# A change to a kernel

A Trainium2 kernel in Tile for eight cores. Each change is traced through the code before it is run; then its result is given, and at the end why.

## The inputs

From the reference program:

~~~python
D_MODEL = 1024
BATCH = 1
SEQ = 2048
DEPTH = 1
N_HEADS = 16
HEAD_DIM = D_MODEL // N_HEADS
N_MIXERS = 2
CHUNK = 64
LEFT_CHUNKS = 8
BAND = (LEFT_CHUNKS + 1) * CHUNK
REL_CLIP = 128
N_REL = (CHUNK - 1) + REL_CLIP + 1
Q_BLOCK = 128
D_FF = int(math.ceil(D_MODEL * 8 / 3 / 256) * 256)
N_A_LAYERS = (DEPTH + N_MIXERS - 1) // N_MIXERS
RMS_EPS = 1e-6
kernel_name = "hybrid_chunkattn_stickbreak_trunk"
_drawn_inputs = setup_float32
def setup_float32(seed: int = 0) -> dict:
    key = jax.random.key(0)
    ks = jax.random.split(key, 12)
    d, f = D_MODEL, D_FF
    nrm = lambda k, shape, fan: jax.random.normal(k, shape, jnp.float32) * (fan ** -0.5)
    gain = lambda k: 1.0 + 0.02 * jax.random.normal(k, (DEPTH, d), jnp.float32)
    return {
        "x": jax.random.normal(ks[0], (BATCH, SEQ, d), jnp.float32),
        "g_pre_mix": gain(ks[1]),
        "g_post_mix": gain(ks[2]),
        "w_qkv": nrm(ks[3], (DEPTH, d, 3 * d), d),
        "w_o": nrm(ks[4], (DEPTH, d, d), d),
        "rel_bias": 0.5 * jax.random.normal(ks[5], (N_A_LAYERS, N_HEADS, N_REL), jnp.float32),
        "g_pre_ffn": gain(ks[6]),
        "g_post_ffn": gain(ks[7]),
        "w_gate": nrm(ks[8], (DEPTH, d, f), d),
        "w_up": nrm(ks[9], (DEPTH, d, f), d),
        "w_down": nrm(ks[10], (DEPTH, f, d), f),
    }
def setup_float32(seed=0):
    import zlib
    import numpy as np
    out = dict(_drawn_inputs(seed))
    spreads = {}
    factors = {'g_post_mix': 3.414, 'g_pre_ffn': 3.305, 'g_post_ffn': 4.957}
    for name, (base, spread) in spreads.items():
        noise = np.random.default_rng([zlib.crc32(name.encode()), seed]).standard_normal(out[name].shape)
        drawn = base * np.exp(spread * noise) if base else spread * noise
        out[name] = __import__('jax').numpy.asarray(drawn.astype(out[name].dtype))
    for name, factor in factors.items():
        out[name] = (out[name] * factor).astype(out[name].dtype)
    return out
def setup_inputs():
    return {k: jnp.asarray(v).astype(jnp.bfloat16) for k, v in setup_float32(0).items()}
~~~

## The kernel

This version passes the check below. Parts that the changes do not touch are left out, as marked.

~~~python
import numpy as np
import concourse.bass as bass
import concourse.tile as tile
from concourse import mybir
from concourse.libnrt import (
    PhysicalAddress,
    get_dma_mask_from_physical,
    logical_to_physical_core_id,
)
BF = mybir.dt.bfloat16
F32 = mybir.dt.float32
ACT = mybir.ActivationFunctionType
ALU = mybir.AluOpType
EPS = 1e-6
H = 16
FF = 2816
NF = 22
FORCE = 0
def input_shard_spec():
    return {"x": (None, ("core_a", "core_b", "hbm"), None)}
def _peer(arm, r):
    lg = arm.logical - arm.logical % 8 + r
    me = logical_to_physical_core_id(arm.logical, arm.node_id_4, trn_type="TRN2")
    phys = logical_to_physical_core_id(lg, arm.node_id_4, trn_type="TRN2")
    pa = PhysicalAddress.from_phys(phys)
    return dict(
        pid=pa.pnc,
        routing_id=pa.rid,
        dma_engine_mask=get_dma_mask_from_physical(me, phys),
    )
def _inc(arm, src):
    lg = arm.logical - arm.logical % 8 + src
    me = logical_to_physical_core_id(arm.logical, arm.node_id_4, trn_type="TRN2")
    phys = logical_to_physical_core_id(lg, arm.node_id_4, trn_type="TRN2")
    return bin(get_dma_mask_from_physical(phys, me)).count("1")
def kernel(tc, ins, outs):
# ... lines 37 to 39 left out
    GROUPS = [list(range(8))]
    POOL, SP = mybir.EngineType.Pool, mybir.EngineType.SP
    from contextlib import ExitStack
    es = ExitStack()
    with es:
        sb = es.enter_context(tc.sbuf_pool(name="sb", bufs=1))
        dr = es.enter_context(
            tc.tile_pool(name="dr", bufs=1, space=bass.MemoryType.DRAM)
        )
        ps = es.enter_context(tc.psum_pool(name="ps", bufs=1))
        def T(name, shape, dtype, offset):
            return sb.tile(shape, dtype, name=name, offset=offset)
        WK, WV, WQ, WO, GA, UP, REST = 0, 16384, 32768, 49152, 65536, 110592, 155648
        cur = [REST]
        def R(name, shape, dtype):
            n = int(np.prod(shape[1:])) * (2 if dtype == BF else 4)
            o = cur[0]
            cur[0] += (n + 31) // 32 * 32
            t = T(name, shape, dtype, o)
            return t
        wk = T("wk", [128, 8, 1024], BF, WK)
        wv = T("wv", [128, 8, 1024], BF, WV)
        wq = T("wq", [128, 8, 1024], BF, WQ)
        wo = T("wo", [128, 8, 1024], BF, WO)
        x_sb = R("x_sb", [128, 2, 1024], BF)
        act0_off = cur[0]
        cur[0] += 5632
        hT = T("hT", [128, 8, 256], BF, act0_off)
        x2 = [x_sb[:, i, :] for i in range(2)]
        gpm = R("gpm", [128, 1024], BF)
        qbd_off = cur[0]
        qbd = R("qbd", [128, 2, 8, 2, 128], BF)
        kt_own = R("kt_own", [128, 8, 256], BF)
# ... lines 73 to 76 left out
        eb = R("eb", [128, H, 2, 128], BF)
        ident = R("ident", [128, 128], BF)
        anti = R("anti", [128, 128], BF)
        gT = R("gT", [128, 16], F32)
# ... lines 81 to 86 left out
        def after(inst, *others):
            for o in others:
                tc.add_manual_dep(
                    inst.ins, o.ins.name,
                    mybir.DependencyInfo(mybir.DependencyClass.Sync, mybir.DependencyReason.DATA),
                    reason="bound the loads in flight",
                )
        def in_order(inst, other):
            tc.add_manual_dep(
                inst.ins, other.ins.name,
                mybir.DependencyInfo(mybir.DependencyClass.NoSync, mybir.DependencyReason.DATA),
                reason="issue the loads in this order",
            )
        stream = []
        def load(dst, src, ahead=4, behind=None):
            d = nc.sync.dma_start(out=dst, in_=src)
            if stream:
                in_order(d, stream[-1])
            if behind is None and len(stream) >= ahead:
                behind = stream[-ahead]
            if behind is not None:
                after(d, behind)
            stream.append(d)
            return d
        rb = T("rb", [H, 192], BF, GA)
        ext = T("ext", [H, 384], BF, GA + 512)
        nb = T("nb", [H, 1], F32, GA + 2048)
        graw = T("graw", [16, 128], BF, GA + 4096)
        x_v = x_d[0].rearrange("(t p) c -> p t c", p=128)
        wqkv_v = wqkv_d[0].rearrange("(k p) c -> p k c", p=128)
        nc.sync.dma_start(out=x_sb[:, 0, :], in_=x_v[:, 0, :])
        nc.scalar.dma_start(out=x_sb[:, 1, :], in_=x_v[:, 1, :])
        nc.sync.dma_start(
            out=graw[0:8, :], in_=ins["g_pre_mix"][0].rearrange("(a b) -> a b", b=128)
        )
        nc.scalar.dma_start(
            out=graw[8:16, :], in_=ins["g_pre_ffn"][0].rearrange("(a b) -> a b", b=128)
        )
        for k0 in range(0, 8, 2):
            load(wk[:, k0 : k0 + 2, :], wqkv_v[:, k0 : k0 + 2, 1024:2048], 99)
        nc.gpsimd.dma_start(out=rb[:], in_=ins["rel_bias"][0])
        warm = T("warm", [128, 128], BF, UP + 4096)
        nc.vector.memset(warm[:], 0.0)
        nc.vector.memset(mhalf, -0.5)
        nc.vector.memset(kt_halo[:], 0.0)
        nc.gpsimd.memset(ext[:], 1.0)
        wps = ps.tile([128, 128], F32, name="wps", tag="acc", bufs=2)
        for _ in range(23):
            nc.tensor.matmul(wps[:], lhsT=warm[:], rhs=warm[:], start=True, stop=True)
        nc.gpsimd.memset(anti[:], 0.0)
        nc.gpsimd.affine_select(
            out=anti[:], in_=anti[:], compare_op=ALU.not_equal, fill=1.0, base=-127,
            pattern=[[1, 128]], channel_multiplier=1,
        )
        nc.gpsimd.memset(ident[:], 0.0)
        nc.gpsimd.affine_select(
            out=ident[:], in_=ident[:], compare_op=ALU.not_equal, fill=1.0, base=0,
            pattern=[[-1, 128]], channel_multiplier=1,
        )
        nc.gpsimd.memset(v_halo[:, 1], 0.0)
        nstat = [0]
        rstd_last = []
        def st_col():
            c = nstat[0]
            nstat[0] += 1
            return stat[:, c : c + 1]
        def rstd_of(last, first=None):
            r, e = st_col(), st_col()
            if first is None:
                nc.gpsimd.tensor_scalar(e, last, EPS, None, ALU.add)
            else:
                f = st_col()
                nc.gpsimd.tensor_scalar(f, first, EPS, None, ALU.add)
                nc.gpsimd.tensor_tensor(e, last, f, ALU.add)
            rstd_last[:] = [nc.gpsimd.tensor_tensor(r, e, mhalf, ALU.pow)]
            return r
        sq = [T(f"sq{t}", [128, 1024], BF, UP + 2048 * t) for t in range(2)]
        dg = [T(f"dg{t}", [128, 128], F32, UP + 4608 + 512 * t) for t in range(2)]
        ones = T("ones", [128, 128], F32, UP + 5632)
        nc.vector.memset(ones[:], 1.0)
        ms = [st_col(), st_col()]
        nc.scalar.activation(sq[0][:], x_sb[:, 0, :], ACT.Square, scale=1.0 / 32, accum_out=ms[0])
        tps = {}
        for t in range(2):
            tt = ps.tile([128, 2, 4, 128], F32, name="tp", tag="st", bufs=2)
            for k0 in (0, 4):
                tps[t, k0] = tp = tt[:, k0 // 4]
                for k in range(4):
                    nc.tensor.matmul(
                        tp[:, k, :], lhsT=x_sb[:, t, (k0 + k) * 128 : (k0 + k + 1) * 128],
                        rhs=anti[:], start=True, stop=True,
                    )
            if t == 0:
                gps = ps.tile([128, 512], F32, name="gps", tag="o", bufs=2)
                nc.tensor.matmul(gps[:, 0:16], lhsT=graw[:], rhs=ident[0:16, 0:16], start=True, stop=True)
                nc.vector.tensor_copy(gT[:], gps[:, 0:16])
        for k in (0, 2):
            for t in range(2):
                dve_h = nc.vector.tensor_tensor(
                    hT[:, k : k + 2, t * 128 : (t + 1) * 128], tps[t, 0][:, k : k + 2],
                    gT[:, k : k + 2].unsqueeze(2).to_broadcast([128, 2, 128]), ALU.mult,
                )
        for t in range(2):
            for k in range(4):
                act_h = nc.scalar.activation(
                    hT[:, 4 + k, t * 128 : (t + 1) * 128], tps[t, 4][:, k], ACT.Copy,
                    scale=gT[:, 4 + k : 5 + k],
                )
        sq_1 = nc.vector.scalar_tensor_tensor(
            sq[1][:], x_sb[:, 1, :], 1.0 / 1024, x_sb[:, 1, :], ALU.mult, ALU.mult, accum_out=ms[1]
        )
        after(sq_1, dve_h)
# ... lines 199 to 203 left out
        ext_d = dr.tile([H, 384], BF, name="ext_d")
# ... lines 205 to 207 left out
        junk = T("junk", [H, 192], F32, GA + 9216)
        def count(v, lo, hi, c):
            o = junk if v.shape[0] == H else junkl
            nc.vector.scalar_tensor_tensor(o[:], v, lo, v, ALU.max, ALU.is_equal, accum_out=cnt[0 : v.shape[0], c : c + 1])
            nc.vector.scalar_tensor_tensor(o[:], v, hi, v, ALU.min, ALU.is_equal, accum_out=cnt[0 : v.shape[0], c + 1 : c + 2])
        one = st_col()
        nc.gpsimd.memset(one, 1.0)
        for k0 in range(0, 8, 2):
# ... lines 216 to 226 left out
        kacc = [ps.tile([128, 2, 256], F32, name="kacc", tag="acc", bufs=2)[:] for j in range(2)]
        kacc2 = ps.tile([128, 2, 2, 256], F32, name="kacc", tag="st", bufs=2)
        kacc += [kacc2[:, 0], kacc2[:, 1]]
        for k0 in range(0, 8, 2):
# ... lines 231 to 236 left out
        rps = ps.tile([128, 512], F32, name="rps", tag="o", bufs=2)
# ... lines 238 to 250 left out
        va = ps.tile([128, 2, 512], F32, name="va", tag="st", bufs=2)
        for n in range(2):
            vacc[0, n] = va[:, n]
            vacc[1, n] = ps.tile([128, 512], F32, name="va", tag="acc", bufs=2)[:]
        for k0 in range(0, 8, 2):
# ... lines 256 to 272 left out
        pieces = []
# ... lines 274 to 277 left out
        ) as cc:
            for arm in tc.SwitchCoreId([POOL], n=256):
                rank = arm.logical % 8
                if rank == 7:
                    cc.wait_entry_barrier(synchronizes=[kt_halo[:], v_halo[:]])
                for i, (own, _, slot) in enumerate(pieces):
                    for d in (1, 2):
# ... lines 285 to 288 left out
                for i, (_, _, slot) in enumerate(pieces):
                    inc = sum(_inc(arm, rank - d) for d in (1, 2) if rank - d >= 0)
                    if inc:
                        cc.wait_inc(
                            cc.sems[i], inc, acquire=[slot(0), slot(1)], expected_ns=(5000, 7000)[i]
                        )
        PB = [
# ... lines 296 to 298 left out
        OT = T("OT", [128, 8, 128], BF, WK + 12288)
# ... lines 300 to 304 left out
        def q_proj(m):
            qa = ps.tile([128, 512], F32, name="qa", tag="acc", bufs=2)
            for k in range(8):
                nc.tensor.matmul(
                    qa[:, 0:256], lhsT=wq[:, k, m * 128 : (m + 1) * 128], rhs=hT[:, k, :],
                    start=(k == 0), stop=(k == 7),
                )
            qv = qa[:, 0:256].rearrange("p (t q) -> p t q", q=128)[:, :, ::-1]
            rv = rbc[:].rearrange("p (t q) -> p t q", q=128)[:, :, ::-1]
            last = nc.vector.scalar_tensor_tensor(qbd[:, :, m, 0, :], qv, 0.125, rv, ALU.mult, ALU.mult)
            return last
        def kt_tile(i, m):
            if i < 4:
                return kt_halo[:, i // 2, m, (i % 2) * 128 : (i % 2 + 1) * 128]
            return kt_own[:, m, (i - 4) * 128 : (i - 3) * 128]
        def v_tile(i, h):
            if i < 4:
                return v_halo[:, i // 2, i % 2, h, :]
            return v_own[:, i - 4, h, :]
        npb = [0]
        pbuf = {}
        def scores(qt, m):
            pair = PB[npb[0] // 2 % 5]
            npb[0] += 1
            P = pbuf[qt, m] = pair[:, m % 2]
            half = [slice(0, 64), slice(64, 128)]
            s = ps.tile([128, 2, 4, 128], F32, name="s", tag="st", bufs=2)
# ... lines 332 to 342 left out
            s = ps.tile([128, 2, 4, 128], F32, name="s", tag="st", bufs=2)
# ... lines 344 to 353 left out
        def bias(qt, m, *behind):
            P = pbuf[qt, m]
            ebv = eb[:, 2 * m : 2 * m + 2, ::-1, :].rearrange("p h t q -> p t h q")
            after(nc.vector.tensor_tensor(P[:, 3:5], P[:, 3:5], ebv, ALU.mult), *behind)
        ops = {}
        on_done = {}
        def pv(qt, m):
            P = pbuf[qt, m]
            if m % 2 == 0:
                ops[qt] = ps.tile([128, 4, 65], F32, name="o", tag="acc" if qt and m >= 4 else "o", bufs=2)
# ... lines 364 to 378 left out
        def out_steps(qt, On, OT, mg, tag="acc", behind=None):
            for half in range(2):
                tp = ps.tile([128, 4, 128], BF, name="tpo", tag=tag, bufs=2)
# ... lines 382 to 387 left out
            for n in range(2):
                ma = ps.tile([128, 512], F32, name="ma", tag="acc", bufs=2)
# ... lines 390 to 417 left out
            nc.vector.tensor_scalar(h2[:], x2[qt], r2, None, ALU.mult)
        def out_proj(*args):
            for _ in out_steps(*args):
                pass
        def ffn_in(qt, tag="acc"):
            for half in range(2):
                tp2 = ps.tile([128, 4, 128], BF, name="tp2", tag=tag, bufs=2)
                for k in range(4):
                    nc.tensor.transpose(tp2[:, k, :], h2[:, (4 * half + k) * 128 : (4 * half + k + 1) * 128], ident[:])
                nc.vector.tensor_tensor(
                    h2T[qt][:, 4 * half : 4 * half + 4], tp2[:],
                    gT[:, 8 + 4 * half : 12 + 4 * half].unsqueeze(2).to_broadcast([128, 4, 128]), ALU.mult,
                )
        nth = [0]
        def ffn_up(rt, j):
            if j % 2:
                a = ps.tile([128, 2, 2, 128], F32, name="gu", tag="acc", bufs=2)
            else:
                a = ps.tile([128, 2, 2, 2, 128], F32, name="gu", tag="st", bufs=2)[:, 0]
            for gi, w in enumerate((wg, wu)):
                for c in range(2):
                    f = 2 * j + c
                    for k in range(8):
                        nc.tensor.matmul(
                            a[:, gi, c, :], lhsT=w[:, k, f * 128 : (f + 1) * 128], rhs=h2T[rt][:, k, :],
                            start=(k == 0), stop=(k == 7),
                        )
            t = th[nth[0] % 2]
            nth[0] += 1
            nc.scalar.activation(t[:], a[:, 0], ACT.Tanh, scale=0.5)
            nc.vector.scalar_tensor_tensor(t[:], t[:], 1.0, a[:, 0], ALU.add, ALU.mult)
            nc.vector.scalar_tensor_tensor(
                act[rt][:, 2 * j : 2 * j + 2, :], t[:], 0.5, a[:, 1], ALU.mult, ALU.mult
            )
        def with_true_max():
            for t in range(2):
                nc.sync.dma_start(out=x_sb[:, t, :], in_=x_v[:, t, :])
            a0 = act[0][:].rearrange("p a b -> p (a b)")
            a1 = act[1][:].rearrange("p a b -> p (a b)")
            fon = [a0[:, 0:1024], a0[:, 1024:2048]]
            P = a0[:, 2048:2688]
            PT = a1[:, 2048:2688].rearrange("p (t q) -> p t q", q=128)
            tab = a1[:, 0:2048].rearrange("p (h t k) -> p h t k", h=8, t=2)
            frb, fext = a0[0:H, 2048:2240], a0[0:H, 2240:2624]
            rbd = ins["rel_bias"][0]
            nc.sync.dma_start(out=frb, in_=rbd)
            nc.sync.dma_start(
                out=b191[:], in_=bass.AP(rbd.tensor, rbd.offset + 191, [[0, 128], [192, H]]),
                allow_slow_non_contiguous=True,
            )
            nc.vector.tensor_copy(fext[:, 64:256], frb)
            nc.vector.tensor_copy(fext[:, 0:64], frb[:, 0:1].to_broadcast([H, 64]))
            nc.vector.tensor_copy(fext[:, 256:384], frb[:, 191:192].to_broadcast([H, 128]))
            fext_d = dr.tile([H, 384], BF, name="fext_d")
            nc.sync.dma_start(out=fext_d[:], in_=fext)
            fd = fext_d[:]
            far = stat[:, nstat[0] : nstat[0] + H]
            nstat[0] += H
            nc.vector.tensor_copy(far, b191[:])
            absent = []
            for slot in range(2):
                c = st_col()
                nc.vector.tensor_scalar(c, v_halo[:, slot, 0, 0, 64:65], -1.0, 3e38, ALU.add, ALU.mult)
                absent.append(c)
            here = st_col()
            nc.vector.memset(here, 0.0)
            ma, mb = st_col(), st_col()
            for g in range(2):
                nc.sync.dma_start(
                    out=tab, in_=bass.AP(fd.tensor, fd.offset + 384 * 8 * g, [[1, 128], [384, 8], [1, 256]])
                )
                for qt in range(2):
                    for hh in range(8):
                        h = 8 * g + hh
                        m, a = h // 2, h % 2
                        sab = ps.tile([128, 2, 4, 128], F32, name="sab", tag="st", bufs=2)
                        sa, sc = sab[:, 0], sab[:, 1]
                        for t in range(5):
                            s_t = sa[:, t] if t < 4 else sc[:, 0]
                            nc.tensor.matmul(
                                s_t, lhsT=qbd[64 * a : 64 * a + 64, qt, m, 0, :],
                                rhs=kt_tile(qt + t, m)[64 * a : 64 * a + 64], start=True, stop=True
                            )
                        for t in range(5):
                            s_t = sa[:, t] if t < 4 else sc[:, 0]
                            mk = absent[(qt + t) // 2] if qt + t < 4 else here
                            if t < 3:
                                nc.vector.tensor_scalar(s_t, s_t, far[:, h : h + 1], mk, ALU.add, ALU.add)
                            else:
                                nc.vector.scalar_tensor_tensor(s_t, s_t, mk, tab[:, hh, 4 - t], ALU.add, ALU.add)
                        nc.vector.memset(sa[64:128, 0, 64:128], -3e38)
                        nc.vector.memset(sc[0:64, 0, 0:64], -3e38)
                        nc.vector.tensor_reduce(ma, sa.rearrange("p t k -> p (t k)"), mybir.AxisListType.X, ALU.max)
                        nc.vector.tensor_reduce(mb, sc[:, 0], mybir.AxisListType.X, ALU.max)
                        nc.vector.tensor_scalar(ma, ma, mb, -1.0, ALU.max, ALU.mult)
                        nc.scalar.activation(P[:, 0:512], sa.rearrange("p t k -> p (t k)"), ACT.Exp, bias=ma)
                        nc.scalar.activation(P[:, 512:640], sc[:, 0], ACT.Exp, bias=ma)
                        pt = ps.tile([128, 8, 128], BF, name="pt", tag="acc", bufs=2)
                        for t in range(5):
                            nc.tensor.transpose(pt[:, t], P[:, t * 128 : (t + 1) * 128], ident[:])
                        nc.vector.tensor_copy(PT, pt[:, 0:5])
                        o = ps.tile([128, 4, 65], F32, name="fo", tag="acc", bufs=2)
                        for t in range(5):
                            nc.tensor.matmul(
                                o[:, 0], lhsT=PT[:, t], rhs=v_tile(qt + t, h), start=(t == 0), stop=(t == 4)
                            )
                        lv = linv[qt][:, h : h + 1]
                        nc.vector.reciprocal(lv, o[:, 0, 64:65])
                        nc.vector.tensor_scalar(fon[qt][:, h * 64 : h * 64 + 64], o[:, 0, 0:64], lv, None, ALU.mult)
            for qt in range(2):
                out_proj(
                    qt, fon[qt], a1[:, 0:1024].rearrange("p (k q) -> p k q", q=128), a1[:, 1024:2048]
                )
                ffn_in(qt)
            for qt in range(2):
                for j in range(NF // 2):
                    ffn_up(qt, j)
        def wdt(f):
            return (wd_k[:, f] if f < 8 else wd_v[:, f - 8] if f < 16 else wd_q[:, f - 16])
        order = list(range(16, NF)) + list(range(8, 16)) + list(range(8))
        def down_mms(rt, n, ya):
            for i, f in enumerate(order):
                nc.tensor.matmul(
                    ya[:], lhsT=act[rt][:, f, :], rhs=wdt(f)[:, n * 512 : (n + 1) * 512],
                    start=(i == 0), stop=(i == NF - 1),
                )
        def ffn_down(rt, ya_done=None):
            parts = []
            for n in range(2):
                sl = slice(n * 512, (n + 1) * 512)
                if n == 0 and ya_done is not None:
                    ya = ya_done
                else:
                    ya = ps.tile([128, 512], F32, name="ya", tag="acc", bufs=2)
                    down_mms(rt, n, ya)
                c = st_col()
                nc.scalar.activation(junk3[:, sl], ya[:], ACT.Square, scale=1.0 / 32, accum_out=c)
                nc.vector.tensor_tensor(yg[:, sl], ya[:], gpf[:, sl], ALU.mult)
                parts.append(c)
            r = rstd_of(parts[1], parts[0])
            for n in range(2):
                sl = slice(n * 512, (n + 1) * 512)
                nc.vector.scalar_tensor_tensor(oo0[:, sl], yg[:, sl], r, x2[rt][:, sl], ALU.mult, ALU.add)
        ARMS = [POOL, SP]
        def gather_first(cc):
            out_v = out[0].rearrange("(r t p) c -> p r t c", t=2, p=128)
            for arm in tc.SwitchCoreId(ARMS, n=256):
                rank = arm.logical % 8
                if rank:
                    cc.remote_dma(recv0[:, rank], oo0[:], remote_sem=cc.sems[rank % 2], **_peer(arm, 0))
                else:
                    cc.wait_entry_barrier(synchronizes=[recv0[:, 1:]] + [g[:] for g in recv1])
                    nc.sync.dma_start(out=out_v[:, 0, 0], in_=oo0[:])
                    for first in (2, 1):
                        cc.wait_inc(
                            cc.sems[first % 2], sum(_inc(arm, s) for s in range(first, 8, 2)),
                            acquire=[recv0[:, first::2]],
                        )
                        for s in range(first, 8, 2):
                            nc.sync.dma_start(out=out_v[:, s, 0], in_=recv0[:, s])
        def down_pieces(cc):
            for w in (2, 4):
                step = 128 // w
                nc.vector.tensor_tensor(
                    pair[w][:].rearrange("p (a b) -> p a b", a=w),
                    ident[:, 0:step].unsqueeze(1).to_broadcast([128, w, step]),
                    ident[:, step : 2 * step].unsqueeze(1).to_broadcast([128, w, step]), ALU.add,
                )
                for i in range(2, w):
                    nc.vector.tensor_tensor(
                        pair[w][:].rearrange("p (a b) -> p a b", a=w), pair[w][:].rearrange("p (a b) -> p a b", a=w),
                        ident[:, i * step : (i + 1) * step].unsqueeze(1).to_broadcast([128, w, step]), ALU.add,
                    )
            rps2 = ps.tile([128, 512], F32, name="rps2", tag="o", bufs=2)
            def finish(i, w, ya):
                nw = 1024 // w
                c, e, r = (late[:, 3 * i + j : 3 * i + j + 1] for j in range(3))
                nc.tensor.matmul(rps2[:, i : i + 1], lhsT=pair[w][:], rhs=c, start=True, stop=True)
                nc.scalar.activation(e, rps2[:, i : i + 1], ACT.Sqrt, bias=eps[:], scale=1.0)
                nc.vector.tensor_tensor(yg[:, 0:nw], ya[:, 0:nw], gpfc[w][:], ALU.mult)
                nc.vector.reciprocal(r, e)
                nc.vector.scalar_tensor_tensor(oo1[i][:], yg[:, 0:nw], r, x2c[i][:], ALU.mult, ALU.add)
                gather_piece(cc, i, pieces1[i][0], w)
            before = None
            for i, (q0, w) in enumerate(pieces1):
                nr, nw = 128 // w, 1024 // w
                ya = ps.tile([128, 512], F32, name="ya", tag="acc", bufs=2)
                for j, f in enumerate(order):
                    if j == 6 and before:
                        finish(*before)
                    for n in range(w):
                        nc.tensor.matmul(
                            ya[nr * n : nr * n + nr, 0:nw], lhsT=act[1][:, f, q0 : q0 + nr],
                            rhs=wdt(f)[:, n * nw : (n + 1) * nw], start=(j == 0), stop=(j == NF - 1),
                            tile_position=(0, nr * n),
                        )
                nc.scalar.activation(
                    junk3[:, 0:nw], ya[:, 0:nw], ACT.Square, scale=1.0 / 32, accum_out=late[:, 3 * i : 3 * i + 1]
                )
                before = (i, w, ya)
            finish(*before)
        def gather_piece(cc, i, q0, w):
            nr, nw = 128 // w, 1024 // w
            rows = out[0].rearrange("(s q) c -> s q c", s=8)[:, 128 + q0 : 128 + q0 + nr, :]
            got = recv1[i]
            even_odd = cc.sems[2 * i + 2 : 2 * i + 4]
            for arm in tc.SwitchCoreId(ARMS, n=256):
                rank = arm.logical % 8
                if rank and w == 2:
                    cc.remote_dma(got[:, rank], oo1[i][:], remote_sem=even_odd[rank % 2], **_peer(arm, 0))
                elif rank:
                    b, g = rank // 2, rank % 2
                    for n in range(w):
                        cc.remote_dma(
                            got[nr * b : nr * b + nr, g, n * nw : (n + 1) * nw], oo1[i][nr * n : nr * n + nr],
                            remote_sem=even_odd[rank % 2], **_peer(arm, 0),
                        )
                else:
                    nc.sync.dma_start(out=rows[0].rearrange("q (n c) -> n q c", n=w), in_=oo1[i][:])
                    for first in (2, 1):
                        block = got[:, first::2] if w == 2 else got[nr * (first // 2) : 128, first % 2]
                        cc.wait_inc(
                            even_odd[first % 2],
                            sum(_inc(arm, s) for s in range(first, 8, 2)) * (1 if w == 2 else w),
                            acquire=[block],
                        )
                        if w == 2:
                            for n in range(w):
                                nc.sync.dma_start(
                                    out=rows[first::2, :, n * nw : (n + 1) * nw].rearrange("s q c -> q s c"),
                                    in_=block[nr * n : nr * n + nr],
                                )
                        else:
                            nc.sync.dma_start(out=rows[first::2], in_=block)
        q_proj(0)
        q_proj(1)
        scores(0, 0)
        q_last = q_proj(2)
        wo_v = wo_d[0].rearrange("(k p) c -> p k c", p=128)
        for k0 in (0, 4):
            after(load(wo[:, k0 : k0 + 4], wo_v[:, k0 : k0 + 4], 99), q_last)
        load(gpm[:], ins["g_post_mix"][0].partition_broadcast(128), 99)
        g_v = ins["w_gate"][0].rearrange("(k p) c -> p k c", p=128)
        u_v = ins["w_up"][0].rearrange("(k p) c -> p k c", p=128)
        for c0 in range(0, FF, 352):
            load(wg[:, :, c0 : c0 + 352], g_v[:, :, c0 : c0 + 352])
            load(wu[:, :, c0 : c0 + 352], u_v[:, :, c0 : c0 + 352])
        for m in range(1, 6):
            scores(0, m)
# ... lines 667 to 669 left out
        for m in range(8):
            bias(0, m, q_last)
            nc.gpsimd.memset(pbuf[0, m][0:64, 4, :, 0:64], 0.0)
        h2 = T("h2", [128, 1024], BF, WQ + 12288)
        h2T = [T("h2T0", [128, 8, 128], BF, WQ + 14336), None]
        act = [T("act0", [128, NF, 128], BF, act0_off), None]
        d_v = ins["w_down"][0].rearrange("(f p) c -> p f c", p=128)
        wd_q = T("wd_q", [128, 6, 1024], BF, WQ)
        for f in range(0, 6, 2):
            load(wd_q[:, f : f + 2], d_v[:, 16 + f : 18 + f])
        steps = out_steps(0, On[:], OT[:], mg[:], behind=(1, 3))
        for m in range(4):
# ... lines 682 to 691 left out
        for _ in range(3):
# ... lines 693 to 700 left out
        for _ in steps:
            pass
        for _ in range(1 + 6):
            next(steps1)
        ffn_in(0, "o")
        for _ in steps1:
# ... lines 707 to 713 left out
        for f in range(0, 8, 2):
            load(wd_v[:, f : f + 2], d_v[:, 8 + f : 10 + f])
        wd_k = T("wd_k", [128, 8, 1024], BF, WK)
        for f in range(0, 8, 2):
            load(wd_k[:, f : f + 2], d_v[:, f : f + 2])
        act[1] = T("act1", [128, NF, 128], BF, eb_off)
        ffn_up(0, 9)
        ffn_up(0, 10)
        count(linv[0][:], 1e-25, 1e10, 0)
        count(linv[1][:], 1e-25, 1e10, 2)
        fps = ps.tile([128, 512], F32, name="fps", tag="o", bufs=2)
        nc.tensor.matmul(fps[0:1, 0:6], lhsT=one, rhs=cnt[:], start=True, stop=True)
        tot = st_col()
        nc.vector.tensor_reduce(tot[0:1], fps[0:1, 0:6], mybir.AxisListType.X, ALU.add)
        nc.vector.tensor_scalar(flag[:], tot[0:1], float(4 * 128 * H + 2 * 192 * H + FORCE), None, ALU.not_equal)
        for j in range(NF // 2):
            ffn_up(1, j)
        ya_first = ps.tile([128, 512], F32, name="ya_first", tag="o", bufs=2)
        down_mms(0, 0, ya_first)
        unsafe = nc.values_load(flag[0:1, 0:1], min_val=0, max_val=1)
        with tc.If(unsafe == 1, preferred_fallthrough_block=True):
            with_true_max()
            down_mms(0, 0, ya_first)
        recv0 = T("recv0", [128, 8, 1024], BF, WO)
        gpf = T("gpf", [128, 1024], BF, qbd_off + 5632)
        load(gpf[:], ins["g_post_ffn"][0].partition_broadcast(128), 99)
        oo0 = T("oo0", [128, 1024], BF, qbd_off + 7680)
        yg = T("yg", [128, 1024], BF, qbd_off + 11776)
        junk3 = T("junk3", [128, 1024], BF, qbd_off + 13824)
        pieces1 = ((0, 2), (64, 4), (96, 4))
        recv1 = [
            T("recv1_0", [128, 8, 512], BF, GA), T("recv1_1", [128, 2, 1024], BF, GA + 8192),
            T("recv1_2", [128, 2, 1024], BF, GA + 12288),
        ]
        x2c = [T(f"x2c{i}", [128, 1024 // w], BF, UP + 1024 * i) for i, (_, w) in enumerate(pieces1)]
        oo1 = [T(f"oo1_{i}", [128, 1024 // w], BF, UP + 3072 + 1024 * i) for i, (_, w) in enumerate(pieces1)]
        gpfc = {w: T(f"gpfc{w}", [128, 1024 // w], BF, UP + 6144 + 512 * w) for w in (2, 4)}
        pair = {w: T(f"pair{w}", [128, 128], F32, UP + 9216 + 256 * w) for w in (2, 4)}
        late = T("late", [128, 10], F32, UP + 10752)
        eps = T("eps", [128, 1], F32, UP + 10816)
        gpfd = ins["g_post_ffn"][0]
        for i, (q0, w) in enumerate(pieces1):
            nr, nw = 128 // w, 1024 // w
            if i < 2:
                load(gpfc[w][:], bass.AP(gpfd.tensor, gpfd.offset, [[nw, w], [0, nr], [1, nw]]), 99)
            for n in range(w):
                load(x2c[i][nr * n : nr * n + nr], x_sb[q0 : q0 + nr, 1, n * nw : (n + 1) * nw], 99)
        nc.vector.memset(eps[:], EPS)
        nc.scalar.activation(late[:, 9:10], eps[:], ACT.Sqrt)
        ffn_down(0, ya_first)
        with tc.collective(
            replica_groups=GROUPS, shared_outs=[recv0[:, 1:]] + [g[:] for g in recv1], sems=8,
            alternate_barrier_sems=True,
        ) as cc:
            gather_first(cc)
            down_pieces(cc)
        assert nstat[0] <= 79, nstat[0]
~~~

## The check

Each version is built for the chip and then run in the instruction-level simulator with its race detector on. The run must end, and the outputs must be finite and agree with the reference within bounds. A version can fail by a data race, a semaphore race, a deadlock, NaN or inf, wrong values, a read of memory that it has not written, or a refusal by the build. The simulator fills memory that was never written with NaN and refuses most reads of bytes that still belong to an earlier tile. Tile gives a tile its slot at its first write; tiles of one tag take their slots in the order in which the code first writes them, while other ready work may be reordered; a deadlock over slots is found when the kernel is built.

## Change 1, to the kernel above

~~~diff
--- before.py
+++ after.py
@@ -125,7 +125,7 @@
         for k0 in range(0, 8, 2):
             load(wk[:, k0 : k0 + 2, :], wqkv_v[:, k0 : k0 + 2, 1024:2048], 99)
         nc.gpsimd.dma_start(out=rb[:], in_=ins["rel_bias"][0])
-        warm = T("warm", [128, 128], BF, UP + 4096)
+        warm = T("warm", [128, 128], BF, UP + 5120)
         nc.vector.memset(warm[:], 0.0)
         nc.vector.memset(mhalf, -0.5)
         nc.vector.memset(kt_halo[:], 0.0)
@@ -524,6 +524,8 @@
                         lv = linv[qt][:, h : h + 1]
                         nc.vector.reciprocal(lv, o[:, 0, 64:65])
                         nc.vector.tensor_scalar(fon[qt][:, h * 64 : h * 64 + 64], o[:, 0, 0:64], lv, None, ALU.mult)
+            for k0 in (0, 4):
+                nc.sync.dma_start(out=wo[:, k0 : k0 + 4], in_=wo_v[:, k0 : k0 + 4])
             for qt in range(2):
                 out_proj(
                     qt, fon[qt], a1[:, 0:1024].rearrange("p (k q) -> p k q", q=128), a1[:, 1024:2048]
@@ -535,105 +537,74 @@
         def wdt(f):
             return (wd_k[:, f] if f < 8 else wd_v[:, f - 8] if f < 16 else wd_q[:, f - 16])
         order = list(range(16, NF)) + list(range(8, 16)) + list(range(8))
-        def down_mms(rt, n, ya):
-            for i, f in enumerate(order):
-                nc.tensor.matmul(
-                    ya[:], lhsT=act[rt][:, f, :], rhs=wdt(f)[:, n * 512 : (n + 1) * 512],
-                    start=(i == 0), stop=(i == NF - 1),
-                )
-        def ffn_down(rt, ya_done=None):
-            parts = []
-            for n in range(2):
-                sl = slice(n * 512, (n + 1) * 512)
-                if n == 0 and ya_done is not None:
-                    ya = ya_done
-                else:
-                    ya = ps.tile([128, 512], F32, name="ya", tag="acc", bufs=2)
-                    down_mms(rt, n, ya)
-                c = st_col()
-                nc.scalar.activation(junk3[:, sl], ya[:], ACT.Square, scale=1.0 / 32, accum_out=c)
-                nc.vector.tensor_tensor(yg[:, sl], ya[:], gpf[:, sl], ALU.mult)
-                parts.append(c)
-            r = rstd_of(parts[1], parts[0])
-            for n in range(2):
-                sl = slice(n * 512, (n + 1) * 512)
-                nc.vector.scalar_tensor_tensor(oo0[:, sl], yg[:, sl], r, x2[rt][:, sl], ALU.mult, ALU.add)
-        ARMS = [POOL, SP]
-        def gather_first(cc):
-            out_v = out[0].rearrange("(r t p) c -> p r t c", t=2, p=128)
-            for arm in tc.SwitchCoreId(ARMS, n=256):
-                rank = arm.logical % 8
-                if rank:
-                    cc.remote_dma(recv0[:, rank], oo0[:], remote_sem=cc.sems[rank % 2], **_peer(arm, 0))
-                else:
-                    cc.wait_entry_barrier(synchronizes=[recv0[:, 1:]] + [g[:] for g in recv1])
-                    nc.sync.dma_start(out=out_v[:, 0, 0], in_=oo0[:])
-                    for first in (2, 1):
-                        cc.wait_inc(
-                            cc.sems[first % 2], sum(_inc(arm, s) for s in range(first, 8, 2)),
-                            acquire=[recv0[:, first::2]],
-                        )
-                        for s in range(first, 8, 2):
-                            nc.sync.dma_start(out=out_v[:, s, 0], in_=recv0[:, s])
-        def down_pieces(cc):
+        pieces = ((0, 0, 2), (0, 64, 2), (1, 0, 2), (1, 64, 4), (1, 96, 4))
+        def prep():
             for w in (2, 4):
-                step = 128 // w
-                nc.vector.tensor_tensor(
-                    pair[w][:].rearrange("p (a b) -> p a b", a=w),
-                    ident[:, 0:step].unsqueeze(1).to_broadcast([128, w, step]),
-                    ident[:, step : 2 * step].unsqueeze(1).to_broadcast([128, w, step]), ALU.add,
-                )
-                for i in range(2, w):
-                    nc.vector.tensor_tensor(
-                        pair[w][:].rearrange("p (a b) -> p a b", a=w), pair[w][:].rearrange("p (a b) -> p a b", a=w),
-                        ident[:, i * step : (i + 1) * step].unsqueeze(1).to_broadcast([128, w, step]), ALU.add,
+                nr, nw = 128 // w, 1024 // w
+                load(gpfc[w], bass.AP(gpfd.tensor, gpfd.offset, [[nw, w], [0, nr], [1, nw]]), 99)
+            for i, (rt, q0, w) in enumerate(pieces):
+                nr, nw = 128 // w, 1024 // w
+                for n in range(w):
+                    load(x2c[i][nr * n : nr * n + nr, :], x_sb[q0 : q0 + nr, rt, n * nw : (n + 1) * nw], 99)
+        def down_mms(i, ya, before=None):
+            rt, q0, w = pieces[i]
+            nr, nw = 128 // w, 1024 // w
+            for j, f in enumerate(order):
+                if j == 6 and before:
+                    before()
+                for n in range(w):
+                    nc.tensor.matmul(
+                        ya[nr * n : nr * n + nr, 0:nw], lhsT=act[rt][:, f, q0 : q0 + nr],
+                        rhs=wdt(f)[:, n * nw : (n + 1) * nw], start=(j == 0), stop=(j == NF - 1),
+                        tile_position=(0, nr * n),
                     )
-            rps2 = ps.tile([128, 512], F32, name="rps2", tag="o", bufs=2)
-            def finish(i, w, ya):
+        def down_pieces(cc, ya):
+            sums = ps.tile([128, 512], F32, name="sums", tag="o", bufs=2)
+            def square(i, ya):
+                nw = 1024 // pieces[i][2]
+                nc.scalar.activation(
+                    junk3[:, 0:nw], ya[:, 0:nw], ACT.Square, scale=1.0 / 32, accum_out=late[:, 3 * i : 3 * i + 1]
+                )
+            def finish(i, ya):
+                w = pieces[i][2]
                 nw = 1024 // w
                 c, e, r = (late[:, 3 * i + j : 3 * i + j + 1] for j in range(3))
-                nc.tensor.matmul(rps2[:, i : i + 1], lhsT=pair[w][:], rhs=c, start=True, stop=True)
-                nc.scalar.activation(e, rps2[:, i : i + 1], ACT.Sqrt, bias=eps[:], scale=1.0)
-                nc.vector.tensor_tensor(yg[:, 0:nw], ya[:, 0:nw], gpfc[w][:], ALU.mult)
+                nc.tensor.matmul(sums[:, i : i + 1], lhsT=pair[w][:], rhs=c, start=True, stop=True)
+                nc.scalar.activation(e, sums[:, i : i + 1], ACT.Sqrt, bias=eps[:], scale=1.0)
+                nc.vector.tensor_tensor(yg[:, 0:nw], ya[:, 0:nw], gpfc[w], ALU.mult)
                 nc.vector.reciprocal(r, e)
-                nc.vector.scalar_tensor_tensor(oo1[i][:], yg[:, 0:nw], r, x2c[i][:], ALU.mult, ALU.add)
-                gather_piece(cc, i, pieces1[i][0], w)
-            before = None
-            for i, (q0, w) in enumerate(pieces1):
-                nr, nw = 128 // w, 1024 // w
-                ya = ps.tile([128, 512], F32, name="ya", tag="acc", bufs=2)
-                for j, f in enumerate(order):
-                    if j == 6 and before:
-                        finish(*before)
-                    for n in range(w):
-                        nc.tensor.matmul(
-                            ya[nr * n : nr * n + nr, 0:nw], lhsT=act[1][:, f, q0 : q0 + nr],
-                            rhs=wdt(f)[:, n * nw : (n + 1) * nw], start=(j == 0), stop=(j == NF - 1),
-                            tile_position=(0, nr * n),
-                        )
-                nc.scalar.activation(
-                    junk3[:, 0:nw], ya[:, 0:nw], ACT.Square, scale=1.0 / 32, accum_out=late[:, 3 * i : 3 * i + 1]
-                )
-                before = (i, w, ya)
-            finish(*before)
-        def gather_piece(cc, i, q0, w):
+                nc.vector.scalar_tensor_tensor(mine[i], yg[:, 0:nw], r, x2c[i], ALU.mult, ALU.add)
+                gather_piece(cc, i)
+            for i in range(len(pieces)):
+                square(i, ya)
+                if i + 1 < len(pieces):
+                    nxt = ps.tile([128, 512], F32, name="ya", tag="acc", bufs=2)
+                    down_mms(i + 1, nxt, lambda: finish(i, ya))
+                    ya = nxt
+                else:
+                    finish(i, ya)
+        def gather_piece(cc, i):
+            rt, q0, w = pieces[i]
             nr, nw = 128 // w, 1024 // w
-            rows = out[0].rearrange("(s q) c -> s q c", s=8)[:, 128 + q0 : 128 + q0 + nr, :]
-            got = recv1[i]
-            even_odd = cc.sems[2 * i + 2 : 2 * i + 4]
-            for arm in tc.SwitchCoreId(ARMS, n=256):
+            rows = out[0].rearrange("(s q) c -> s q c", s=8)[:, 128 * rt + q0 : 128 * rt + q0 + nr, :]
+            got = recv[i]
+            even_odd = cc.sems[2 * i : 2 * i + 2]
+            for arm in tc.SwitchCoreId([POOL, SP], n=256):
                 rank = arm.logical % 8
                 if rank and w == 2:
-                    cc.remote_dma(got[:, rank], oo1[i][:], remote_sem=even_odd[rank % 2], **_peer(arm, 0))
+                    cc.remote_dma(got[:, rank], mine[i], remote_sem=even_odd[rank % 2], **_peer(arm, 0))
                 elif rank:
                     b, g = rank // 2, rank % 2
                     for n in range(w):
                         cc.remote_dma(
-                            got[nr * b : nr * b + nr, g, n * nw : (n + 1) * nw], oo1[i][nr * n : nr * n + nr],
+                            got[nr * b : nr * b + nr, g, n * nw : (n + 1) * nw], mine[i][nr * n : nr * n + nr],
                             remote_sem=even_odd[rank % 2], **_peer(arm, 0),
                         )
                 else:
-                    nc.sync.dma_start(out=rows[0].rearrange("q (n c) -> n q c", n=w), in_=oo1[i][:])
+                    if i == 0:
+                        cc.wait_entry_barrier(synchronizes=into)
+                    if w == 4:
+                        nc.sync.dma_start(out=rows[0].rearrange("q (n c) -> n q c", n=w), in_=mine[i])
                     for first in (2, 1):
                         block = got[:, first::2] if w == 2 else got[nr * (first // 2) : 128, first % 2]
                         cc.wait_inc(
@@ -644,8 +615,8 @@
                         if w == 2:
                             for n in range(w):
                                 nc.sync.dma_start(
-                                    out=rows[first::2, :, n * nw : (n + 1) * nw].rearrange("s q c -> q s c"),
-                                    in_=block[nr * n : nr * n + nr],
+                                    out=rows[first % 2 :: 2, :, n * nw : (n + 1) * nw].rearrange("s q c -> q s c"),
+                                    in_=got[nr * n : nr * n + nr, first % 2 :: 2],
                                 )
                         else:
                             nc.sync.dma_start(out=rows[first::2], in_=block)
@@ -717,6 +688,11 @@
         for f in range(0, 8, 2):
             load(wd_k[:, f : f + 2], d_v[:, f : f + 2])
         act[1] = T("act1", [128, NF, 128], BF, eb_off)
+        wo_f = wo[:].rearrange("p k c -> p (k c)")
+        x2c = [wo_f[:, 512 * i : 512 * i + 1024 // w] for i, (_, _, w) in enumerate(pieces)]
+        gpfc = {w: wo_f[:, 3072 + 256 * w : 3072 + 256 * w + 1024 // w] for w in (2, 4)}
+        gpfd = ins["g_post_ffn"][0]
+        prep()
         ffn_up(0, 9)
         ffn_up(0, 10)
         count(linv[0][:], 1e-25, 1e10, 0)
@@ -729,42 +705,38 @@
         for j in range(NF // 2):
             ffn_up(1, j)
         ya_first = ps.tile([128, 512], F32, name="ya_first", tag="o", bufs=2)
-        down_mms(0, 0, ya_first)
+        down_mms(0, ya_first)
         unsafe = nc.values_load(flag[0:1, 0:1], min_val=0, max_val=1)
         with tc.If(unsafe == 1, preferred_fallthrough_block=True):
             with_true_max()
-            down_mms(0, 0, ya_first)
-        recv0 = T("recv0", [128, 8, 1024], BF, WO)
-        gpf = T("gpf", [128, 1024], BF, qbd_off + 5632)
-        load(gpf[:], ins["g_post_ffn"][0].partition_broadcast(128), 99)
-        oo0 = T("oo0", [128, 1024], BF, qbd_off + 7680)
-        yg = T("yg", [128, 1024], BF, qbd_off + 11776)
-        junk3 = T("junk3", [128, 1024], BF, qbd_off + 13824)
-        pieces1 = ((0, 2), (64, 4), (96, 4))
-        recv1 = [
-            T("recv1_0", [128, 8, 512], BF, GA), T("recv1_1", [128, 2, 1024], BF, GA + 8192),
-            T("recv1_2", [128, 2, 1024], BF, GA + 12288),
-        ]
-        x2c = [T(f"x2c{i}", [128, 1024 // w], BF, UP + 1024 * i) for i, (_, w) in enumerate(pieces1)]
-        oo1 = [T(f"oo1_{i}", [128, 1024 // w], BF, UP + 3072 + 1024 * i) for i, (_, w) in enumerate(pieces1)]
-        gpfc = {w: T(f"gpfc{w}", [128, 1024 // w], BF, UP + 6144 + 512 * w) for w in (2, 4)}
-        pair = {w: T(f"pair{w}", [128, 128], F32, UP + 9216 + 256 * w) for w in (2, 4)}
-        late = T("late", [128, 10], F32, UP + 10752)
-        eps = T("eps", [128, 1], F32, UP + 10816)
-        gpfd = ins["g_post_ffn"][0]
-        for i, (q0, w) in enumerate(pieces1):
-            nr, nw = 128 // w, 1024 // w
-            if i < 2:
-                load(gpfc[w][:], bass.AP(gpfd.tensor, gpfd.offset, [[nw, w], [0, nr], [1, nw]]), 99)
-            for n in range(w):
-                load(x2c[i][nr * n : nr * n + nr], x_sb[q0 : q0 + nr, 1, n * nw : (n + 1) * nw], 99)
+            prep()
+            down_mms(0, ya_first)
+        late = T("late", [128, 16], F32, UP + 5120)
+        eps = T("eps", [128, 1], F32, UP + 5184)
         nc.vector.memset(eps[:], EPS)
-        nc.scalar.activation(late[:, 9:10], eps[:], ACT.Sqrt)
-        ffn_down(0, ya_first)
+        nc.scalar.activation(late[:, 15:16], eps[:], ACT.Sqrt)
+        pair = {w: T(f"pair{w}", [128, 128], F32, UP + 5216 + 256 * w) for w in (2, 4)}
+        for w in (2, 4):
+            pw = pair[w][:].rearrange("p (a b) -> p a b", a=w)
+            for i in range(1, w):
+                nr = 128 // w
+                nc.vector.tensor_tensor(
+                    pw, ident[:, 0:nr].unsqueeze(1).to_broadcast([128, w, nr]) if i == 1 else pw,
+                    ident[:, i * nr : (i + 1) * nr].unsqueeze(1).to_broadcast([128, w, nr]), ALU.add,
+                )
+        yg = T("yg", [128, 512], BF, UP)
+        junk3 = T("junk3", [128, 512], BF, UP + 1024)
+        mine, recv, into = [], [], []
+        for i, (_, _, w) in enumerate(pieces):
+            if w == 2:
+                recv.append(T(f"recv{i}", [128, 8, 512], BF, GA + 8192 * i))
+                mine.append(recv[i][:, 0])
+                into.append(recv[i][:, 1:])
+            else:
+                recv.append(T(f"recv{i}", [128, 2, 1024], BF, GA + 8192 * i - 4096 * (i == 4)))
+                mine.append(T(f"mine{i}", [128, 256], BF, UP + 2048 + 512 * i)[:])
+                into.append(recv[i][:])
         with tc.collective(
-            replica_groups=GROUPS, shared_outs=[recv0[:, 1:]] + [g[:] for g in recv1], sems=8,
-            alternate_barrier_sems=True,
+            replica_groups=GROUPS, shared_outs=into, sems=2 * len(pieces), alternate_barrier_sems=True
         ) as cc:
-            gather_first(cc)
-            down_pieces(cc)
-        assert nstat[0] <= 79, nstat[0]
+            down_pieces(cc, ya_first)
~~~

### Trace

1. The diff, hunk by hunk.
 - `warm` moves from UP+4096 to UP+5120 (256 bytes).
 - `with_true_max` reloads `wo` in two SP DMAs before `out_proj`.
 - `down_mms`, `ffn_down`, `gather_first`, `down_pieces` and `gather_piece` become five pieces over both row tiles. Added: `prep`, `square`, `finish`, tag "o" tile `sums`, tag "acc" tiles `ya`, semaphores 2i and 2i+1.
 - The output DMA indexes `rows[first % 2 :: 2]` and `got[..., first % 2 :: 2]`.
 - `x2c` and `gpfc` become views of `wo`; `prep()` runs before `ffn_up(0, 9)` and again in the If.
 - The tail places `late`, `eps`, `pair`, `yg`, `junk3`, `mine`, `recv` and `into` in UP and GA. `sems` becomes 10, and the `nstat` assert goes.

2. `warm` now covers UP+5120..5376. `sq` covers 0..4096, `dg[0]` 4608..5120, `dg[1]` 5120..5632, `ones` 5632..6144. Does `dg[1]` destroy `warm`? The printed readers of `warm` are the 23 matmuls before any `dg` use, and `dg[1]` is first written in left-out lines after that. Placed tiles over one another, as `act0` over `hT`, wait for the older tile's readers. A left-out later read of `warm` would change this, but none is printed.

3. Name binding. `prep` reads `gpfc`, `x2c` and `gpfd`; all three are assigned just above the first `prep()`. `wo_v` is assigned before `with_true_max()` is called. `late`, `pair`, `eps`, `yg`, `junk3`, `mine`, `recv` and `into` are assigned before `down_pieces(cc, ya_first)`. The name `pieces` was used by the first collective, whose printed loops have already run when it is rebound.
 The closure `lambda: finish(i, ya)` runs inside `down_mms(i + 1, nxt, ...)`, before `ya = nxt`. It therefore takes the old `i` and old `ya`; the inner `i` of `down_mms` is separate.

4. Views of `wo`, in elements: `x2c` 0..512, 512..1024, 1024..1536, 1536..1792, 2048..2304; `gpfc[2]` 3584..4096; `gpfc[4]` 4096..4352. They are disjoint and inside 8192. Does `prep` overwrite weights still needed? Both generators are exhausted before it (`for _ in steps`, `for _ in steps1`), so their reads of `wo` are earlier accesses of the same tile. The fallback reloads `wo` before `out_proj`, and `prep()` after it restores the views from the new `x_sb`. In the old code `out_proj` read `wo` in the If without a reload, so no tile had claimed WO by then.

5. Is `x_sb` final when `prep` copies it? `nc.vector.tensor_scalar(h2[:], x2[qt], r2, ...)` ends `out_steps`; the residual update stands in left-out lines before it. Both row tiles are through. Shapes: for piece 3, partitions 32n..32n+32 take `x_sb[64:96, 1, 256n:256n+256]`.

6. `load` in the If calls `in_order(d, stream[-1])` on a load outside it. Can that cycle? The edge points back to an earlier instruction, as data dependencies into the If do, and no load follows the If. The printed loads are 4+2+1+16+3+4+4, and the first `prep` adds 2+14; even with eight more in left-out lines, two preps give 74, under 99. No extra `behind` arises.

7. Placement in bytes. GA: `recv` at 0, 8192, 16384 (8192 each), then 24576 and 28672 (4096 each), ending at 32768 below 45056. UP: `yg` 0..1024, `junk3` 1024..2048, `mine3` 3584..4096, `mine4` 4096..4608, `late` 5120..5184, `eps` 5184..5188, `pair[2]` 5728..6240, `pair[4]` 6240..6752. There is no overlap. These lie over `wg` and `wu`, whose last readers are `ffn_up(1, 10)` and the If's `ffn_up`, both earlier in the code.

8. PSUM accumulation. Piece 0 writes partitions 0..63 and 64..127, columns 0..511, with tile columns 0 and 64; pieces 3 and 4 write four 32-partition strips, columns 0..255. Do the interleaved `start` flags clear each other? The Trainium skill's PSUM page says that the cleared region is the bank times the quadrants written, so each strip keeps its own bits. All 128 partitions read by `square` are written. The If's second `down_mms(0, ya_first)` restarts every strip.

9. PSUM slots. Tag "o" runs `fps`, `ya_first`, `sums`: `sums` needs only `fps`, which `tot` has finished reading. Tag "acc" runs pieces 1, 2, 3, 4: piece 3 needs piece 1's slot, and `finish(1)`, its last reader, is emitted inside piece 2 at j == 6. No matmul waits for a later one on PE. `sums` column i is written and then read by ACT before the next column's matmul, and same-bank accesses by two engines are serialized.

10. Normalization. `pair[w]` sums the identity blocks, so `pair[w][p, q]` is 1 when p and q agree modulo nr; the product gives each strip row the full mean square. Its first write, at i = 1, reads only `ident`, so no unwritten `pair` is read. `late` uses columns 3i..3i+2, last 14, plus 15 for the warming Sqrt. Each `c` is written by `square` before `finish` reads it. Vector operands in SBUF all start at partition 0.

11. Exchange. For i = 0 on rank 3: `mine[0]` is `recv[0][:, 0]`, sent to slot 3 on rank 0, semaphore 1. Could a remote write strike rank 0's own slot? Senders use slots 1..7, and `into` is `[:, 1:]`. The first printed action of rank 0's arm at i = 0 is `wait_entry_barrier(synchronizes=into)`, before any wait on data.
 Even wait: sources 2, 4, 6 on semaphore 2i, acquiring slots 2, 4, 6. The DMA then reads slots 0, 2, 4, 6; slot 0 comes from the local vector write, which Tile orders with the DMA. Odd wait: sources 1, 3, 5, 7 on 2i+1. For w = 4 the amount is times four, matching four sends per source. Piece 4 uses semaphores 8 and 9, within `sems=10`, so no pair is shared.

12. Coverage. With w = 2, `rows[0::2]` and `rows[1::2]` give all eight blocks, shape [64, 4, 512] on both sides for n = 0, 1. With w = 4, `rows[0]` comes from `mine`, 2, 4, 6 from partitions 32..127 of half 0, and 1, 3, 5, 7 from all of half 1. Rows 0, 64, 128, 192 and 224 with lengths 64, 64, 64, 32, 32 fill 256. The never-written `got[0:32, 0]` is not read.

13. Removed waits. `gather_first` carried the entry barrier, now at i == 0; `ffn_down`'s GpSimd statistics go together with their reader. Rank 0's SP blocks on arrivals, but the copies in `prep` were issued before, and peers depend on rank 0 only for the entry signal. No cycle appears.

14. Weighing. Nothing printed leads to a fault. The riskiest new access is the output DMA over slot 0, locally written, together with remotely filled slots; `acquire=[block]` for 2, 4, 6 and the tracked write of `mine[i]` close it. The residue lies in left-out uses of `warm` and in builder limits on ten semaphores or on the load edge into the If. The forecast is a pass.

Verdict before the run: it passes the check (chance of passing: 77 in 100).

### Result

The version passed the check.

## Why change 1 passed

A near version deadlocked:

~~~text
concourse.bass_interp.DeadlockException: Deadlock detected!
Tile mine4_5286 (needed by I-7927, InstTensorScalarPtr from kernel.py::576) is waiting for a slot of tag 'offset=114688 bytes=512 bufs=1 align_bytes=32' of pool 'sb' (bufs=1); live tiles on the bytes of that tag's free slots: late_5268.
If tiles on the same bytes must be live at the same time, give one of them other bytes, for example with offset= or a larger ring window.
Core 0, ins I-7928, BassTileSwitchBlock from kernel.py::592 deadlocked waiting for instruction I-7927, InstTensorScalarPtr from kernel.py::576 to complete in instruction I-7928
[cut]
~~~

From that version to this one:

~~~diff
--- before.py
+++ after.py
@@ -126,5 +126,5 @@
             load(wk[:, k0 : k0 + 2, :], wqkv_v[:, k0 : k0 + 2, 1024:2048], 99)
         nc.gpsimd.dma_start(out=rb[:], in_=ins["rel_bias"][0])
-        warm = T("warm", [128, 128], BF, UP + 4096)
+        warm = T("warm", [128, 128], BF, UP + 5120)
         nc.vector.memset(warm[:], 0.0)
         nc.vector.memset(mhalf, -0.5)
@@ -712,9 +712,9 @@
             prep()
             down_mms(0, ya_first)
-        late = T("late", [128, 16], F32, UP + 4096)
-        eps = T("eps", [128, 1], F32, UP + 4160)
+        late = T("late", [128, 16], F32, UP + 5120)
+        eps = T("eps", [128, 1], F32, UP + 5184)
         nc.vector.memset(eps[:], EPS)
         nc.scalar.activation(late[:, 15:16], eps[:], ACT.Sqrt)
-        pair = {w: T(f"pair{w}", [128, 128], F32, UP + 4192 + 256 * w) for w in (2, 4)}
+        pair = {w: T(f"pair{w}", [128, 128], F32, UP + 5216 + 256 * w) for w in (2, 4)}
         for w in (2, 4):
             pw = pair[w][:].rearrange("p (a b) -> p a b", a=w)
~~~

The easiest place to break was the packing of small tiles in UP. `mine` for the two w = 4 pieces sits at `UP + 2048 + 512 * i`: i = 3 gives UP+3584..4096, i = 4 gives UP+4096..4608. In this version `late` is 64 bytes at UP+5120, `eps` is at UP+5184 and `pair` covers UP+5728..6752, so all three are clear of `mine`.

In the near version `late` stood at UP+4096..4160. UP is 110592, so that is byte 114688, the offset in the message: `mine4` is "waiting for a slot" there and the live tile is `late_5268`. `pair[2]`, from UP+4704, lay outside `mine4`'s range; `eps`, 4160..4164, lay inside it, yet the message lists `late` alone.

`mine4` is first written by the last `scalar_tensor_tensor(mine[i], yg[:, 0:nw], r, x2c[i], ...)`, whose scalar `r` is a column of `late`. The write needs bytes that are freed only after its own read of `late`, so it waits on itself. The rule, from the message: tiles on the same bytes cannot be live together. `warm` moved by the same 1024 bytes; its need for that is not run.

On a chip. No chip run of this version is shown, and a pass in the simulator leaves that open.

The trace in hindsight. The forecast was right. Step 7 decided it: its byte list puts `mine4` at 4096..4608 and `late` at 5120..5184, recounted and disjoint. It did not say that an overlap there would be a self-wait, because `finish` reads `late` while writing `mine`.

Step 4 says "In the old code `out_proj` read `wo` in the If without a reload, so no tile had claimed WO by then": this matches the printed order, `recv0` being created after the If.

Step 1 lists `finish` and the tag "acc" tiles `ya` as added, though the old code already had both. Steps 2, 5 and 6 rested partly on left-out lines (`dg`, `out_steps`, wv and wq loads). The pass settles, for the simulator, the doubts about ten semaphores, the load edge into the If and the `warm` move.

To carry over. When tiles are placed by hand offsets, list the byte range of each late tile and check that no instruction's output lies on the bytes of another tile that it still reads, since Tile then waits for a release that the same instruction must give.
